# A change to a kernel

A Trainium2 kernel in Tile for eight cores. Each change is traced through the code before it is run; then its result is given, and at the end why.

## The inputs

From the reference program:

~~~python
D_MODEL = 1024
BATCH = 1
SEQ = 128
DEPTH = 2
DEC_BATCH = 1
DEC_SEQ = 1024
PAST_LEN = 128
GRID_W = 64
N_MIXERS = 2
N_FNET = (DEPTH + 1) // 2
N_HGRN = DEPTH // 2
FNET_GROUPS = 4
FNET_GROUP_DIM = D_MODEL // FNET_GROUPS
HGRN_EXPAND = 128
HGRN_HEADS = D_MODEL // HGRN_EXPAND
HGRN_DK = HGRN_EXPAND
HGRN_DV = D_MODEL // HGRN_HEADS
CHUNK = 32
D_FF = 4 * D_MODEL
N_MOD = 6
EPS = 1e-6
POS_BASE = 10000.0
kernel_name = "hybrid_fnet_hgrn2_diffusion_step"
_drawn_inputs = setup_float32
def setup_float32(seed: int = 0) -> dict:
    key = jax.random.key(0)
    ks = jax.random.split(key, 20)
    f32 = jnp.float32
    nrm = lambda k, s, sc: jax.random.normal(k, s, f32) * sc
    return {
        "x_prompt": nrm(ks[0], (BATCH, SEQ, D_MODEL), 1.0),
        "x_sample": nrm(ks[1], (DEC_BATCH, DEC_SEQ, D_MODEL), 1.0),
        "state_hgrn": nrm(ks[2], (DEC_BATCH, N_HGRN, 2, HGRN_HEADS, HGRN_DK, HGRN_DV), 0.5),
        "c": nrm(ks[3], (DEC_BATCH, D_MODEL), 1.0),
        "c_ctx": nrm(ks[4], (D_MODEL,), 1.0),
        "ada_w": nrm(ks[5], (DEPTH, D_MODEL, N_MOD * D_MODEL), 0.5 * D_MODEL ** -0.5),
        "ada_b": nrm(ks[6], (DEPTH, N_MOD * D_MODEL), 0.02),
        "norm_mix": 1.0 + nrm(ks[7], (DEPTH, D_MODEL), 0.05),
        "norm_mlp": 1.0 + nrm(ks[8], (DEPTH, D_MODEL), 0.05),
        "fnet_wo": nrm(ks[9], (N_FNET, D_MODEL, D_MODEL), D_MODEL ** -0.5),
        "hgrn_w_in": nrm(ks[10], (N_HGRN, D_MODEL, 5 * D_MODEL), D_MODEL ** -0.5),
        "hgrn_lb": nrm(ks[11], (2, DEPTH, D_MODEL), 1.0),
        "hgrn_norm": 1.0 + nrm(ks[12], (N_HGRN, HGRN_DV), 0.05),
        "hgrn_wo": nrm(ks[13], (N_HGRN, D_MODEL, D_MODEL), D_MODEL ** -0.5),
        "mlp_w1": nrm(ks[14], (DEPTH, D_MODEL, D_FF), D_MODEL ** -0.5),
        "mlp_w2": nrm(ks[15], (DEPTH, D_FF, D_MODEL), D_FF ** -0.5),
        "norm_final": 1.0 + nrm(ks[16], (D_MODEL,), 0.05),
    }
def setup_float32(seed=0):
    import zlib
    import numpy as np
    out = dict(_drawn_inputs(seed))
    spreads = {}
    factors = {'state_hgrn': 8.0, 'hgrn_norm': 7.179}
    for name, (base, spread) in spreads.items():
        noise = np.random.default_rng([zlib.crc32(name.encode()), seed]).standard_normal(out[name].shape)
        drawn = base * np.exp(spread * noise) if base else spread * noise
        out[name] = __import__('jax').numpy.asarray(drawn.astype(out[name].dtype))
    for name, factor in factors.items():
        out[name] = (out[name] * factor).astype(out[name].dtype)
    return out
def setup_inputs():
    return {k: jnp.asarray(v).astype(jnp.bfloat16) for k, v in setup_float32(0).items()}
~~~

## The kernel

This version passes the check below. Parts that the changes do not touch are left out, as marked.

~~~python
import math
import numpy as np
import ml_dtypes
import concourse.bass as bass
from concourse import mybir
BF = mybir.dt.bfloat16
F32 = mybir.dt.float32
AF = mybir.ActivationFunctionType
OP = mybir.AluOpType
G8 = [list(range(8))]
D = 1024
EPS = 1e-6
# ... lines 13 to 25 left out
def _consts():
# ... lines 27 to 42 left out
    rows = n_tok // GW
    q = d // 4
    omega = 1.0 / (10000.0 ** (np.arange(q, dtype=np.float32) / q))
    r = np.arange(rows, dtype=np.float32)[:, None] * omega[None]
# ... lines 47 to 49 left out
    pos = np.concatenate([np.broadcast_to(er[:, None], (rows, GW, d // 2)),
                          np.broadcast_to(ec[None], (rows, GW, d // 2))], -1).reshape(n_tok, d)
# ... lines 52 to 68 left out
HALF = {"A": (0, 64, ((0, 64, 0),)), "B": (64, 144, ((64, 128, 0), (128, 144, 1))), "F": (0, 144, ((0, 128, 0), (128, 144, 1)))}
R = 8
N = 1152
FDO = {1: 432, 2: 540, 3: 612}
FXO = {4: 648, 8: 684, 12: 756}
class Kernel:
    def __init__(self, tc, ins, outs):
# ... lines 76 to 79 left out
        self.sync, self.vec, self.act, self.gp, self.pe = nc.sync, nc.vector, nc.scalar, nc.gpsimd, nc.tensor
        self.uid = 0
    def ps(self, tag, dt=F32):
        self.uid += 1
        return self.psp.tile([128, 512 if dt == F32 else 1024], dt, name=f"ps{self.uid}", tag=tag, bufs={"acc": 3, "psh": 3, "psn": 2}[tag])
    def dep(self, a, b):
        self.tc.add_manual_dep(a.ins, b.ins.name, mybir.DependencyInfo(mybir.DependencyClass.Sync, mybir.DependencyReason.DATA), reason="order loads")
    def load(self, i, pool=None):
# ... lines 88 to 90 left out
        t = self.wp.tile([128, 4096], BF, name=f"wr{i}", tag="wr", bufs=R) if pool is None else pool.tile([128, 4096], BF, name=f"wr{i}")
# ... lines 92 to 95 left out
        self.ld.append(ins)
        self.chunks[i] = v
    def consumed(self, i):
        if self.hold is not None:
            self.hold.append(i + R)
        else:
            self.load(i + R)
    def bcast(self, pairs, outs_, waits=True):
        tc = self.tc
        with tc.collective(replica_groups=G8, shared_outs=outs_, sems=len(pairs)) as cc:
            incs = []
            for n, grp in enumerate(pairs):
                inc = 0
                for dst, src, kind, pat in grp:
                    inc += cc.remote_dma_broadcast_einops(dst, src, remote_sem=cc.sems[n], **{kind: pat})
                incs.append(inc)
            for n, grp in enumerate(pairs):
                w = cc.wait_inc(cc.sems[n], incs[n], acquire=[g[0] for g in grp])
        return w
    def warm(self, n):
        ps = self.ps("acc")
        for _ in range(n):
            self.pe.matmul(ps[:], lhsT=self.ident, rhs=self.cm[:, 1:5, :], start=True, stop=True)
    def mod_rows(self, n, adw, rows):
        for i in range(2 * n):
            ps = self.ps("psh")
            for j in range(2):
                b = 2 * i + j
                self.pe.matmul(ps[32 * j:32 * j + 32, :], lhsT=self.scb[:], rhs=adw(b // 4, b % 4), start=True, stop=True, tile_position=(0, 32 * j), skip_group_check=True)
            ev = (self.vec.tensor_copy if i % 2 == 0 and n > 1 else self.act.copy)(rows[:, i, :], ps[0:64, :])
        return ev
    def mod_pairs(self, recv, rows):
        return [(recv[0:16, j, :, :].rearrange("p i f -> p (i f)"), rows[32 * j:32 * j + 2, :, :].rearrange("p i f -> p (i f)"), "repeat", "R p f -> S (R p) f") for j in range(2)]
    def mod_cols(self, l, i0, n, recv):
        pst = self.ps("psh")
        ps = pst[:, 0:32 * n].rearrange("p (t c) -> p t c", c=2)
        for t in range(16 * n):
            b, q = t // 4, t % 4
            self.pe.matmul(ps[:, t, :], lhsT=recv[:, b % 2, b // 2, q * 128:(q + 1) * 128], rhs=self.sel[:], start=True, stop=True)
        modT, vec, gT = self.modT[l], self.vec, self.gT
        vec.tensor_copy(modT[:, 16 * i0:16 * (i0 + n), :], ps)
        if i0 == 0:
            for p in range(2):
                vec.scalar_tensor_tensor(out=self.Am[l][:, :, p], in0=modT[:, 8:16, p], scalar=1.0, in1=gT[:, :, l], op0=OP.add, op1=OP.mult)
        if i0 + n == 3:
            for p in range(2):
                vec.scalar_tensor_tensor(out=self.Af[l][:, :, p], in0=modT[:, 32:40, p], scalar=1.0, in1=gT[:, :, 2 + l], op0=OP.add, op1=OP.mult)
    def stat_mm(self, psn, half, c):
        lo, hi, _ = HALF[half]
        self.pe.matmul(psn[:, 0:hi - lo], lhsT=self.ones1k, rhs=self.sqT[:, c, lo:hi], start=(c == 0), stop=(c == 7), skip_group_check=True)
    def resid_sq(self, acc, half, l, g0, c):
        lo, hi, pieces = HALF[half]
# ... lines 148 to 150 left out
    def rstd(self, psn, half):
        lo, hi, _ = HALF[half]
        self.act.activation(out=self.rr[:, lo:hi], in_=psn[:, 0:hi - lo], func=AF.Ln, bias=self.epst[:])
        self.act.activation(out=self.rr[:, lo:hi], in_=self.rr[:, lo:hi], func=AF.Exp, scale=-0.5)
    def apply_mod(self, half, A, l, sh0, dst):
        lo, hi, pieces = HALF[half]
# ... lines 157 to 160 left out
        for k0 in (0, 4):
            ks = slice(k0, k0 + 4)
            self.vec.tensor_tensor(out=u[:, ks, :], in0=self.xT[:, ks, lo:hi], in1=self.rr[:, lo:hi].unsqueeze(1).to_broadcast([128, 4, w]), op=OP.mult)
            if w > 64:
                up = u[:, ks, w - 16:w]
                b16 = lambda x: x.unsqueeze(2).to_broadcast([128, 4, 16])
                self.gp.tensor_tensor(out=up, in0=up, in1=b16(A[:, ks, 1]), op=OP.mult)
                self.gp.tensor_tensor(out=dst(slice(k0, k0 + 4))[:, :, w - 16:w], in0=up, in1=b16(modT[:, sh0 + k0:sh0 + k0 + 4, 1]), op=OP.add)
            a, b, p = pieces[0]
            for k in range(k0, k0 + 4):
                if k in ka:
                    self.act.activation(out=dst(k)[:, 0:b - a], in_=u[:, k, 0:b - a], func=AF.Identity, scale=A[:, k, 0:1], bias=modT[:, sh0 + k, 0:1])
                else:
                    self.vec.tensor_scalar(out=dst(k)[:, 0:b - a], in0=u[:, k, 0:b - a], scalar1=A[:, k, 0:1], scalar2=modT[:, sh0 + k, 0:1], op0=OP.mult, op1=OP.add)
    def proj_out(self, w0, rhs_of, l, mid=None):
        psn = self.ps("psn")
        for c in range(8):
# ... lines 178 to 180 left out
            if c:
                self.stat_mm(psn, "F", c - 1)
# ... lines 183 to 185 left out
        self.stat_mm(psn, "F", 7)
        self.consumed(w0)
        self.consumed(w0 + 1)
        self.rstd(psn, "F")
    def mlp(self, l, after_w1, after, mid=None):
        pe, act, vec = self.pe, self.act, self.vec
        w0 = 18 * l + 2
        hT = self.hT[:].rearrange("p (k t) -> p k t", k=8)
        self.apply_mod("F", self.Af[l], l, 24, lambda k: hT[:, k])
        hid = self.hid
        for j0 in range(0, 32, 3):
            n = min(3, 32 - j0)
            pst = self.ps("psh")
            ps = pst[:, 0:3 * NT].rearrange("p (a t) -> p a t", a=3)
            for jj in range(n):
                j = j0 + jj
                for k in range(8):
                    pe.matmul(ps[:, jj, :], lhsT=self.chunks[w0 + j // 4][:, k, (j % 4) * 128:(j % 4 + 1) * 128], rhs=hT[:, k, :], start=(k == 0), stop=(k == 7))
                if j % 4 == 3:
                    self.consumed(w0 + j // 4)
            r = self.pp.tile([128, 3, NT], BF, name="relu", tag="relu", bufs=2)
# ... lines 207 to 209 left out
        psn = {"A": self.ps("psn"), "B": self.ps("psn")}
        pend = None
        seq = [("A", 0), ("A", 1), ("B", 0), ("A", 2), ("B", 1), ("A", 3), ("B", 2), ("B", 3)] if l == 0 else [("A", 0), ("A", 1), ("A", 2), ("B", 0), ("A", 3), ("B", 1), ("B", 2), ("B", 3)]
        pT = {}
        def flush(psn_, half, c):
            if l == 0:
                self.stat_mm(psn_, half, c)
            else:
                lo, hi, _ = HALF[half]
                w = hi - lo
                self.pe.matmul(psn_[0:w, 0:1], lhsT=self.sqT[:, c, lo:hi], rhs=self.ones1k[:, 0:1], start=(c == 0), stop=(c == 7), skip_group_check=True)
                self.pe.transpose(pT[half][0:w, c * 128:(c + 1) * 128], self.u[:, 8 * lo + c * w:8 * lo + (c + 1) * w], self.ident)
        for n, (half, q) in enumerate(seq):
            lo, hi, _ = HALF[half]
            w = hi - lo
            if l == 1 and half not in pT:
                pT[half] = self.ps("psh", BF)
            for c in (2 * q, 2 * q + 1):
# ... lines 228 to 232 left out
                self.resid_sq(acc, half, l, 40, c)
                if l == 1:
                    act.activation(out=self.u[:, 8 * lo + c * w:8 * lo + (c + 1) * w], in_=self.xT[:, c, lo:hi], func=AF.Copy, scale=self.gT[:, c, 4:5])
                if l == 1 and pend and pend[1] == "A" and pend[2] == 7:
                    after(psn["A"], "A", pT.get("A"))
                pend = (psn[half], half, c)
                if l == 0 and half == "A" and c == 7:
                    flush(*pend)
                    after(psn["A"], "A", None)
                    pend = None
            if half == "B":
# ... lines 244 to 248 left out
        after(psn["B"], "B", pT.get("B"))
    def run(self):
        tc = self.tc
        with tc.sbuf_pool(name="pers", bufs=1) as self.pp, tc.psum_pool(name="ps", bufs=1) as self.psp:
            with tc.sbuf_pool(name="wpool", bufs=1) as self.wp:
                self.setup()
                self.fnet()
                with tc.sbuf_pool(name="hg", bufs=1, reuse_waits="tile") as self.hp:
                    self.hgrn()
                with tc.sbuf_pool(name="wp2", bufs=1, reuse_waits="tile") as wp2, tc.sbuf_pool(name="fin", bufs=1, reuse_waits="tile") as self.fin:
# ... lines 259 to 261 left out
    def setup(self):
        nc, ins, I, pp = self.nc, self.ins, self.I, self.pp
        sync, act, vec, gp = self.sync, self.act, self.vec, self.gp
# ... lines 265 to 278 left out
        self.ident, self.ones1k, self.ones128, self.mask_f, self.mask_b = (cm[:, i, :] for i in range(5))
# ... lines 280 to 288 left out
        self.hT = T([128, 8 * NT], BF, "hT")
# ... lines 290 to 293 left out
        self.stf = T([128, 2, 128], BF, "stf")
    def fnet(self):
        tc, nc, ins, I, pid = self.tc, self.nc, self.ins, self.I, self.pid
        sync, act, vec, gp, pe = self.sync, self.act, self.vec, self.gp, self.pe
        ident = self.ident
        with tc.sbuf_pool(name="fnet", bufs=1) as fp:
# ... lines 300 to 308 left out
            rows = fp.tile([64, 6, 512], BF, name="rows")
# ... lines 310 to 318 left out
            gp.dma_start(out=self.rowsg[0:2, :], in_=ins["norm_mix"][:, :])
            gp.dma_start(out=self.rowsg[2:4, :], in_=ins["norm_mlp"][:, :])
            gp.dma_start(out=self.rowsg[4:5, :], in_=ins["norm_final"][:].rearrange("(a f) -> a f", a=1))
            gp.dma_start(out=self.sel[:], in_=I["sel"][:, :])
            gp.dma_start(out=recv[16:17, :, :, :], in_=ins["ada_b"][0:1, :].rearrange("a (i j f) -> a j i f", i=6, j=2))
            gp.dma_start(out=self.lbr[:], in_=ins["hgrn_lb"][:, :, :].rearrange("a b f -> (a b) f"))
            gp.dma_start(out=self.gnr[:], in_=ins["hgrn_norm"][:, :])
# ... lines 326 to 338 left out
            act.activation(out=rst[:], in_=ssq[:], func=AF.Ln, scale=1 / 1024, bias=self.epst[:])
            rexp = act.activation(out=rst[:], in_=rst[:], func=AF.Exp, scale=-0.5)
# ... lines 341 to 348 left out
            self.bcast([[(rcol[:], rst[:, 0:1], "repeat", "R p f -> S p R f"), (rcolp[:], rst[0:16, 1:2], "repeat", "R p f -> S (R p) f")]], [rcol[:], rcolp[:]])
            xcs = fp.tile([128, 8, 128], BF, name="xcs")
            vec.tensor_tensor(out=xcs[:], in0=xc[:, 0:8, :], in1=posC[:], op=OP.add)
            pst = self.ps("psh", BF)
            pst2 = self.ps("psh", BF)
            for k in range(8):
                pe.transpose(pst[:, k * 128:(k + 1) * 128], xs[:, k * 128:(k + 1) * 128], ident)
                pe.transpose(pst2[:, k * 16:(k + 1) * 16], xp[:, k * 128:(k + 1) * 128], ident[0:16, 0:16])
            psg = self.ps("psn")
            for k in range(8):
                pe.matmul(psg[:, k * 5:k * 5 + 5], lhsT=self.rowsg[:, k * 128:(k + 1) * 128], rhs=ident[0:5, 0:5], start=True, stop=True)
            act.copy(self.xT[:, :, 0:128], pst[:].rearrange("p (k t) -> p k t", k=8))
            act.copy(self.xT[:, :, 128:NT], pst2[:, 0:128].rearrange("p (k t) -> p k t", k=8))
            act.copy(self.gT[:], psg[:, 0:40].rearrange("p (k t) -> p k t", k=8))
            act.activation(out=Tt[:, :, 256:384], in_=Tt[:, :, 0:128], func=AF.Copy, scale=-1.0)
# ... lines 364 to 381 left out
            for o, s, sc in ((2, 0, rt), (3, 0, -rt), (4, 1, rt), (5, 1, -rt)):
                vec.scalar_tensor_tensor(out=Y[:, o, :], in0=pq[:, s, :], scalar=sc, in1=ab[:, 4 + 2 * s, :], op0=OP.mult, op1=OP.add)
# ... lines 384 to 387 left out
            for n_ev, m1 in enumerate((8, 2, 6, 0, 4, 1, 7, 3, 5)):
                pz = self.ps(("psh", "acc")[n_ev % 2])
# ... lines 390 to 401 left out
                (vec.tensor_copy if n_ev % 2 else act.copy)(dst.rearrange("p d c u -> p c d u"), src)
            ev = self.mod_rows(3, lambda i, j: adw[i][:, j * 512:(j + 1) * 512], rows)
# ... lines 404 to 408 left out
            self.bcast([[(fl(Zr), fl(Z), "rearrange", "R p S f -> S p R f")], self.mod_pairs(recv, rows)], [Zr[:], recv[:]])
            self.mod_cols(0, 0, 3, recv)
            AF0 = fp.tile([128, 8, 2], F32, name="AF0")
            dc = fp.tile([128, 8, 2], F32, name="dc")
            for p, (L, nrm) in enumerate(((1024, 1 / 512.0), (128, 1 / math.sqrt(128 * 256.0)))):
# ... lines 414 to 417 left out
            for k in range(8):
                vec.tensor_scalar(out=U[:, k, :, 0:128], in0=Zr[:, k, :, 0:128], scalar1=AF0[:, k, 0:1], scalar2=None, op0=OP.mult)
                act.activation(out=U[:, k, :, 128:NT], in_=Zr[:, k, :, 128:NT], func=AF.Identity, scale=AF0[:, k, 1:2])
# ... lines 421 to 423 left out
            for g in range(4):
                g2 = slice(2 * g, 2 * g + 2)
                pst = self.ps("psh")
                px = pst[:, 0:2 * NT].rearrange("p (o t) -> p o t", o=2)
                for o in range(2):
                    i = 0
                    for kb in range(2):
                        for cs in range(2):
                            pe.matmul(px[:, o, :], lhsT=CD[:, kb, cs, o * 128:(o + 1) * 128], rhs=U[:, 2 * g + kb, cs, :], start=(i == 0), stop=(i == 3))
                            i += 1
                (act.copy if g % 2 else vec.tensor_copy)(mix[:, g2, :], px)
            self.proj_out(0, lambda k: mix[:, k, :], 0)
    def hgrn(self):
        tc, nc, ins, outs, pid = self.tc, self.nc, self.ins, self.outs, self.pid
        sync, act, vec, gp, pe = self.sync, self.act, self.vec, self.gp, self.pe
        hp, ident = self.hp, self.ident
        sig = [hp.tile([128, N], F32, name=f"sig{d}") for d in range(2)]
        kk = [hp.tile([128, N], BF, name=f"kk{d}") for d in range(2)]
        Bc = [hp.tile([128, N + 1], F32, name=f"B{d}") for d in range(2)]
        qs = hp.tile([128, N], BF, name="qs")
        sg = hp.tile([128, N], BF, name="sg")
        v = hp.tile([128, 9, 128], BF, name="v")
        S0 = hp.tile([128, 2, 128], BF, name="S0")
        stf = self.stf
        lbc = hp.tile([128, 5], F32, name="lbc")
        small = hp.tile([128, 6, 2], F32, name="small")
        hf = self.hid[:].rearrange("p a b -> p (a b)").bitcast(F32)
        Fd = [hf[:, 0:864], hf[:, 864:1728]]
        FEd = [hp.tile([128, 864, 2], BF, name=f"FE{d}") for d in range(2)]
        da = [hp.tile([128, 9], F32, name=f"da{d}") for d in range(2)]
# ... lines 454 to 460 stand in the diff
            t["K4"] = pool.tile([128, 36, 160], BF, name=f"K4{d}")
            t["KX"] = pool.tile([128, 9, 4, 128], BF, name=f"KX{d}")
            return t
        ss = [scan_set(hp, 0), None]
        gp.memset(ss[0]["K4"][:], 0.0)
        gp.memset(ss[0]["KX"][:], 0.0)
        hpp_ctx = tc.sbuf_pool(name="hgp", bufs=1, reuse_waits="tile")
        hpp = hpp_ctx.__enter__()
        win = hpp.tile([128, 8, 5, 128], BF, name="win")
        hall = hpp.tile([128, 9216], BF, name="hall")
# ... lines 471 to 488 stand in the diff
            for s in (1, 2, 0, 4, 3):
                sync.dma_start(out=win[:, :, s, :], in_=ins["hgrn_w_in"][0, :, bass.ds(pid * 128 + s * 1024, 128)].rearrange("(k p) c -> p k c", p=128))
            self.hold = []
            sync.dma_start(out=S0[:], in_=ins["state_hgrn"][0, 0, :, 0, :, :].rearrange("d p f -> p d f"))
        def mid():
            self.mod_cols(1, 0, 1, recv1)
            pl = self.ps("acc")
            pe.matmul(pl[:, 0:4], lhsT=self.lbr[:], rhs=ident[0:4, 0:4], start=True, stop=True)
            pe.matmul(pl[:, 4:5], lhsT=self.gnr[:], rhs=ident[0:1, 0:1], start=True, stop=True)
# ... lines 498 to 513 stand in the diff
        th, hb, hbn, bf = (small[:, i, :] for i in range(4))
        lv = lbc[:, 0:4].rearrange("p (d e) -> p d e", e=2)
        vec.tensor_tensor(out=th, in0=lv[:, :, 1], in1=lv[:, :, 0], op=OP.subtract)
        act.activation(out=th, in_=th, func=AF.Tanh, scale=0.5)
        vec.tensor_scalar(out=hb, in0=th, scalar1=-0.25, scalar2=0.25, op0=OP.mult, op1=OP.add)
        vec.tensor_scalar(out=hbn, in0=th, scalar1=0.25, scalar2=-0.25, op0=OP.mult, op1=OP.add)
# ... lines 520 to 526 stand in the diff
            n = 128 if c == "P" else 512
            for k in range(8):
                rhs = hA[:, :, k, :] if c == "A" else hB[:, :, k, 0:64] if c == "B" else hB[:, :, k, 64:80]
                pe.matmul(ps[:, 0:n], lhsT=win[:, k, s, :], rhs=rhs, start=(k == 0), stop=(k == 7))
            return ps
        def proj_ev(s, c, ps):
            dst, fn, sc = dsts[s]
            if c == "P":
                act.activation(out=dst[:, 1024:N], in_=ps[:, 0:128], func=fn, scale=sc)
            else:
                h = 0 if c == "A" else 64
# ... lines 538 to 544 stand in the diff
            proj(s, "P")
        act.preload_act_table_set("natural_log_exp_and_others")
        sub = lambda o, a, b: gp.tensor_tensor(out=o, in0=a, in1=b, op=OP.subtract)
        bc = lambda x, n, m: x.unsqueeze(2).to_broadcast([128, n, m])
        def prep1a(d):
            gp.memset(Bc[d][:, 0:1], 0.0)
            vec.tensor_scalar(out=kk[d][:], in0=sig[d][:], scalar1=hbn[:, d:d + 1], scalar2=hb[:, d:d + 1], op0=OP.mult, op1=OP.add)
            act.activation(out=sig[d][:], in_=sig[d][:], func=AF.Ln, scale=hb[:, d:d + 1], bias=bf[:, d:d + 1])
        def scan(d):
            B, lf = Bc[d], sig[d]
            vec.tensor_tensor_scan(out=B[:, 1:N + 1], data0=lf[:], data1=lf[:], initial=0.0, op0=OP.add, op1=OP.bypass)
        def rel(d):
            B = Bc[d]
            off = 1 - d
            mid = B[:, 4:N + 1:8]
            vec.tensor_tensor(out=sig[d][:].rearrange("p (a b) -> p a b", b=8), in0=B[:, off:off + N].rearrange("p (a b) -> p a b", b=8), in1=mid.unsqueeze(2).to_broadcast([128, 144, 8]), op=OP.subtract)
        def factors(d):
            fw = d == 0
            F = Fd[d]
            B = Bc[d]
            mid = B[:, 4:N + 1:8]
            midv = mid.rearrange("p (n b j) -> p n b j", b=4, j=4)
            mid16 = mid.rearrange("p (n j) -> p n j", j=16)
            mid4 = mid.rearrange("p (n j) -> p n j", j=4)
            e32 = (B[:, 0:N:32] if fw else B[:, 32:N + 1:32]).rearrange("p (n b) -> p n b", b=4)
            e32b = e32.unsqueeze(3).to_broadcast([128, 9, 4, 4])
            e128s = B[:, 0:N:128]
            e128e = B[:, 128:N + 1:128]
            qb, kb = (e128s, e128e) if fw else (e128e, e128s)
            FQ = F[:, 0:144].rearrange("p (n b j) -> p n b j", b=4, j=4)
            FS = F[:, 144:288].rearrange("p (n j) -> p n j", j=16)
            FK = F[:, 288:432].rearrange("p (n j) -> p n j", j=16)
            for dl in (1, 2, 3):
                o, n = FDO[dl], 4 - dl
                sub(F[:, o:o + 36 * n].rearrange("p (m c) -> p m c", c=n), mid4[:, :, dl:4], mid4[:, :, 0:4 - dl])
            for i in range(3):
                w = 4 * (i + 1)
                o = FXO[w]
                Fx = F[:, o:o + 9 * w].rearrange("p (n c) -> p n c", c=w)
                if fw:
                    sub(Fx, bc(e32[:, :, i + 1], 9, w), mid16[:, :, 0:w])
                else:
                    sub(Fx, mid16[:, :, 16 - w:16], bc(e32[:, :, 2 - i], 9, w))
            if fw:
                sub(FQ, midv, e32b)
                sub(FS, mid16, bc(qb, 9, 16))
                sub(FK, bc(kb, 9, 16), mid16)
            else:
                sub(FQ, e32b, midv)
                sub(FS, bc(qb, 9, 16), mid16)
                sub(FK, mid16, bc(kb, 9, 16))
# ... lines 596 to 606 stand in the diff
            t = ss[d]
            K4, KX = t["K4"], t["KX"]
            diag = K4[:].rearrange("p m (j y) -> p m j y", y=40)[:, :, :, 0:8]
            diagn = K4[:].rearrange("p (n m) y -> p n (m y)", n=9).rearrange("p n (j y) -> p n j y", y=40)[:, :, :, 0:8]
            p42 = lambda x: x.rearrange("p m j (v w) -> p m j v w", w=2)
            r84 = lambda x: x.rearrange("p (m j u) -> p m j u", j=4, u=8)
            def fac(o, m, n):
                return FEd[d][:, o:o + m * n, :].rearrange("p (m c) w -> p m c w", c=n).unsqueeze(3).to_broadcast([128, m, n, 4, 2])
            ops = []
            ops.append(lambda: mul(diag, r84(kk[d][:]), r84(E2d[d][:])))
            ops.append(lambda: mul(t["Qb"][:], qs[:], E1d[d][:]))
            for dl in (1, 2, 3):
                n = 4 - dl
                o0 = 32 * dl if fw else 8 * dl
                dst = K4[:, :, o0:o0 + 40 * n].rearrange("p m (j y) -> p m j y", y=40)[:, :, :, 0:8]
                src = diag[:, :, 0:n, :] if fw else diag[:, :, dl:4, :]
                ops.append(lambda dst=dst, src=src, dl=dl, n=n: mul(p42(dst), p42(src), fac(FDO[dl], 36, n)))
            for i in range(3):
                w = 4 * (i + 1)
                if fw:
                    dst, src = KX[:, :, i + 1, 0:8 * w], diagn[:, :, 0:w, :]
                else:
                    dst, src = KX[:, :, 2 - i, 128 - 8 * w:128], diagn[:, :, 16 - w:16, :]
                dst = dst.rearrange("p n (j u) -> p n j u", u=8)
                ops.append(lambda dst=dst, src=src, w=w: mul(p42(dst), p42(src), fac(FXO[w], 9, w)))
            ops.append(lambda: mul(p42(r84(t["K128"][:])), p42(diag), fac(288, 36, 4)))
            ops.append(lambda: mul(p42(r84(t["Q32"][:])), p42(r84(t["Qb"][:])), fac(0, 36, 4)))
            ops.append(lambda: mul(p42(r84(t["Q128"][:])), p42(r84(t["Qb"][:])), fac(144, 36, 4)))
            return [ops[i] for i in (0, 8, 2, 3, 4, 5, 6, 7, 1, 9, 10)]
        for d in range(2):
            prep1a(d)
        act.preload_act_table_set("silu_and_others")
        scan(0)
        factors(0)
# ... lines 641 to 659 stand in the diff
            ss[1] = scan_set(hs, 1)
            K4, KX = ss[1]["K4"], ss[1]["KX"]
            for j in range(3):
# ... lines 663 to 710 stand in the diff
            ovb = sig[0][:].bitcast(BF)
            ov = ovb[:, 0:N].rearrange("p (r t) -> p r t", r=8)
            ovr = ovb[:, N:2 * N].rearrange("p (r t) -> p r t", r=8)
            def epi_a(g):
                i = min(g) // 3
                sl = slice(3 * i, 3 * i + 3)
                pv = po[i][:, 0:384].rearrange("p (a b) -> p a b", a=3)
                act.activation(out=o2[:, sl, :], in_=pv, func=AF.Square)
                vec.scalar_tensor_tensor(out=og[:, sl, :], in0=pv, scalar=lbc[:, 4:5], in1=sgv[:, sl, :], op0=OP.mult, op1=OP.mult)
            def epi_b(g):
                i = min(g) // 3
                sl = slice(3 * i, 3 * i + 3)
                pm = self.ps("psn")
                pe.matmul(pm[:, 0:384], lhsT=self.ones128, rhs=o2[:, sl, :], start=True, stop=True)
                act.activation(out=pm[:, 0:384], in_=pm[:, 0:384], func=AF.Ln, bias=self.epst[:])
                act.activation(out=rh[:, sl, :], in_=pm[:, 0:384].rearrange("p (a b) -> p a b", a=3), func=AF.Exp, scale=-0.5)
                if i == 2:
                    mul(ov[:, 6:8, 0:128], og[:, 6:8, :], rh[:, 6:8, :])
# ... lines 729 to 743 stand in the diff
            epi_b(GB[1])
# ... lines 745 to 780 stand in the diff
        pe = self.pe
        ps = self.ps("psh")
        n0 = min(tiles)
        for n in tiles:
            o = (n - n0) * 128
            for i in range(4):
                pe.matmul(ps[:, o + 32 * i:o + 32 * i + 32], lhsT=t["KX"][:, n, i, :], rhs=t["Q32"][:, n * 128 + 32 * i:n * 128 + 32 * i + 32], start=(n == tiles[0] and i == 0), stop=False, skip_group_check=True)
        for n in tiles:
            o = (n - n0) * 128
            for b in range(4):
                for i in range(4):
                    cl = 32 * b + 8 * i
                    pe.matmul(ps[32 * b:32 * b + 32, o + cl:o + cl + 8], lhsT=t["K4"][:, 4 * n + b, 32 * i:32 * i + 32], rhs=t["Qb"][:, n * 128 + cl:n * 128 + cl + 8], start=False, stop=True, skip_group_check=True, tile_position=(0, 32 * b))
        return ps
    def sc_mask(self, hp, ps, mask):
        sm = hp.tile([128, 3, 128], BF, name="sm", tag="sm", bufs=2)
        self.vec.tensor_tensor(out=sm[:], in0=ps[:, 0:384].rearrange("p (a b) -> p a b", a=3), in1=mask.unsqueeze(1).to_broadcast([128, 3, 128]), op=OP.mult)
        return sm
    def po_mm(self, d, t, tiles, po, v, sm):
        pe = self.pe
        n0 = min(tiles)
# ... lines 802 to 808 stand in the diff
    def put_states(self):
        stall = self.fin.tile([128, 8, 2, 128], BF, name="stall")
        self.bcast([[(stall[:].rearrange("p r d f -> p r (d f)"), self.stf[:].rearrange("p d f -> p (d f)"), "repeat", "R p f -> S p R f")]], [stall[:]])
        for d in range(2):
            self.sync.dma_start(out=self.outs[2][0, 0, d, :, :, :].rearrange("r p f -> p r f"), in_=stall[:, :, d, :])
    def finish(self, psn, half, pt):
        tc, pe, act, vec, sync = self.tc, self.pe, self.act, self.vec, self.sync
        lo, hi, pieces = HALF[half]
        w = hi - lo
        fp = self.fin
        rs = fp.tile([128, 1], F32, name=f"rs{half}")
        act.activation(out=rs[0:w], in_=psn[0:w, 0:1], func=AF.Ln, bias=self.epst[0:w])
        act.activation(out=rs[0:w], in_=rs[0:w], func=AF.Exp, scale=-0.5)
        ys = fp.tile([80, D], BF, name=f"ys{half}")
        yall = fp.tile([80, 8, D], BF, name=f"yall{half}")
        vec.tensor_scalar(out=ys[0:w, 0:512], in0=pt[0:w, 0:512], scalar1=rs[0:w], scalar2=None, op0=OP.mult)
        act.activation(out=ys[0:w, 512:1024], in_=pt[0:w, 512:1024], func=AF.Copy, scale=rs[0:w])
        self.bcast([[(yall[0:w], ys[0:w], "repeat", "R p f -> S p R f")]], [yall[0:w]])
        o1 = self.outs[1][0, :, :].rearrange("(r p) f -> p r f", p=128)
        if half == "A":
            sync.dma_start(out=o1[0:64], in_=yall[0:64])
        else:
            sync.dma_start(out=o1[64:128], in_=yall[0:64])
            sync.dma_start(out=self.outs[0][0, :, :].rearrange("(r p) f -> p r f", p=16), in_=yall[64:80])
~~~

## The check

Each version is built for the chip and then run in the instruction-level simulator with its race detector on. The run must end, and the outputs must be finite and agree with the reference within bounds. A version can fail by a data race, a semaphore race, a deadlock, NaN or inf, wrong values, a read of memory that it has not written, or a refusal by the build. The simulator fills memory that was never written with NaN and refuses most reads of bytes that still belong to an earlier tile. Tile gives a tile its slot at its first write; tiles of one tag take their slots in the order in which the code first writes them, while other ready work may be reordered; a deadlock over slots is found when the kernel is built.

## Change 1, to the kernel above

~~~diff
--- before.py
+++ after.py
@@ -454,7 +454,7 @@
         E1d = [hp.tile([128, N], BF, name="E1"), self.u]
         E2d = [hp.tile([128, N], BF, name="E2"), self.sqT[:].rearrange("p a b -> p (a b)")]
         adw1 = hp.tile([128, 2048], BF, name="adw1_0", tag="adw1")
-        recv1 = hp.tile([17, 2, 2, 512], BF, name="recv1_0", tag="recv1")
+        recv1 = hp.tile([17, 2, 2, 512], BF, name="recv1_0", tag="recv1", bufs=2)
         rows1 = hp.tile([64, 2, 512], BF, name="rows1_0", tag="rows1")
         def scan_set(pool, d):
             t = {n: pool.tile([128, N], BF, name=f"{n}{d}") for n in ("Qb", "Q32", "Q128", "K128")}
@@ -471,18 +471,19 @@
         hA = hall[:, 0:4096].rearrange("p (r k t) -> p r k t", r=8, k=8)
         hB = hall[:, 4096:9216].rearrange("p (r k t) -> p r k t", r=8, k=8)
         hview = {"A": hA, "B": hB}
+        ar1, ar2 = [], []
         sync.dma_start(out=adw1[:], in_=ins["ada_w"][1, :, 0:2048])
         sync.dma_start(out=recv1[16:17, :, :, :], in_=ins["ada_b"][1:2, 0:2048].rearrange("a (i j f) -> a j i f", i=2, j=2))
         def mod1_load(p):
             a = hp.tile([128, 2048], BF, name=f"adw1_{p}", tag="adw1")
-            r = hp.tile([17, 2, 2, 512], BF, name=f"recv1_{p}", tag="recv1")
+            r = hp.tile([17, 2, 2, 512], BF, name=f"recv1_{p}", tag="recv1", bufs=2)
             sync.dma_start(out=a[:], in_=ins["ada_w"][1, :, p * 2048:(p + 1) * 2048])
             sync.dma_start(out=r[16:17, :, :, :], in_=ins["ada_b"][1:2, p * 2048:(p + 1) * 2048].rearrange("a (i j f) -> a j i f", i=2, j=2))
             return a, r
         def mod1_rows(p, ar):
             rows = hp.tile([64, 2, 512], BF, name=f"rows1_{p}", tag="rows1")
             self.mod_rows(1, lambda i, j: ar[0][:, j * 512:(j + 1) * 512], rows)
-            self.bcast([self.mod_pairs(ar[1], rows)], [ar[1][:]])
+            return lambda: self.bcast([self.mod_pairs(ar[1], rows)], [ar[1][:]])
         def after_w1():
             self.mod_rows(1, lambda i, j: adw1[:, j * 512:(j + 1) * 512], rows1)
             self.bcast([self.mod_pairs(recv1, rows1)], [recv1[:]])
@@ -498,16 +499,22 @@
             vec.tensor_copy(lbc[:], pl[:, 0:5])
         def after(psn, half, _):
             lo, hi, _ = HALF[half]
+            if half == "A":
+                ar1.extend(mod1_load(1))
             self.rstd(psn, half)
             src = self.hT[:, 8 * lo:8 * hi].rearrange("p (k t) -> p k t", k=8)
             self.apply_mod(half, self.Am[1], 1, 0, lambda k: src[:, k])
             dst = hview[half].rearrange("p r k t -> p r (k t)")
+            if half == "B":
+                send = mod1_rows(1, ar1)
             self.agw = self.bcast([[(dst, self.hT[:, 8 * lo:8 * hi], "repeat", "R p f -> S p R f")]], [dst])
+            if half == "B":
+                send()
         self.mlp(0, after_w1, after, mid)
         held, self.hold = self.hold, None
         self.ld.append(self.agw)
         self.ld.append(self.agw)
-        ar1 = mod1_load(1)
+        ar2.extend(mod1_load(2))
         for i in held:
             self.load(i)
         act.preload_act_table_set("silu_and_others")
@@ -520,7 +527,7 @@
         vec.tensor_scalar(out=bf, in0=th, scalar1=0.5, scalar2=0.5, op0=OP.mult, op1=OP.add)
         vec.tensor_scalar(out=bf, in0=bf, scalar1=FLOOR, scalar2=None, op0=OP.max)
         vec.tensor_tensor(out=bf, in0=bf, in1=hb, op=OP.add)
-        vT = hp.tile([128, 9, 128], BF, name="vT", tag="kT")[:].rearrange("p a b -> p (a b)")
+        vT = hp.tile([128, 9, 128], BF, name="vT", tag="kT1")[:].rearrange("p a b -> p (a b)")
         dsts = {3: (vT, AF.Copy, 1.0), 0: (qs, AF.Silu, 1.0), 4: (sg, AF.Silu, 1.0), 1: (sig[0], AF.Tanh, 0.5), 2: (sig[1], AF.Tanh, 0.5)}
         def proj_mm(s, c):
             ps = self.ps("psh")
@@ -538,7 +545,7 @@
                 act.activation(out=dst[:, 0:1024].rearrange("p (r t) -> p r t", r=8)[:, :, h:h + 64], in_=ps[:].rearrange("p (r t) -> p r t", r=8), func=fn, scale=sc)
         def proj(s, c):
             proj_ev(s, c, proj_mm(s, c))
-        for s in (1, 2, 0, 4):
+        for s in (1, 2, 0):
             proj(s, "A")
         for s in (1, 2):
             proj(s, "B")
@@ -596,11 +603,12 @@
             sub(da[d][:], e128e, e128s)
         def prep2_act(d):
             sgn = 1.0 if d == 0 else -1.0
-            act.activation(out=E2d[d][:], in_=sig[d][:], func=AF.Exp, scale=-sgn)
-            for a, b in ((0, 432), (432, 864)):
-                act.activation(out=FEd[d][:, a:b, :], in_=Fd[d][:, a:b].unsqueeze(2).to_broadcast([128, b - a, 2]), func=AF.Exp)
-            act.activation(out=E1d[d][:], in_=sig[d][:], func=AF.Exp, scale=sgn)
-            act.activation(out=da[d][:], in_=da[d][:], func=AF.Exp)
+            fe = lambda a, b: act.activation(out=FEd[d][:, a:b, :], in_=Fd[d][:, a:b].unsqueeze(2).to_broadcast([128, b - a, 2]), func=AF.Exp)
+            return [lambda: act.activation(out=E2d[d][:], in_=sig[d][:], func=AF.Exp, scale=-sgn),
+                    lambda: fe(0, 432),
+                    lambda: fe(432, 864),
+                    lambda: act.activation(out=E1d[d][:], in_=sig[d][:], func=AF.Exp, scale=sgn),
+                    lambda: act.activation(out=da[d][:], in_=da[d][:], func=AF.Exp)]
         mul = lambda o, a, b: vec.tensor_tensor(out=o, in0=a, in1=b, op=OP.mult)
         def prep2_dve(d):
             fw = d == 0
@@ -641,19 +649,31 @@
         rel(0)
         scan(1)
         factors(1)
+        rel(1)
+        proj(4, "A")
         for s in (0, 4):
             proj(s, "B")
             proj(s, "P")
+        self.mod_cols(1, 1, 1, ar1[1])
         act.preload_act_table_set("natural_log_exp_and_others")
-        prep2_act(0)
+        e0, e1 = prep2_act(0), prep2_act(1)
+        o0, o1 = prep2_dve(0), None
+        for e in e0:
+            e()
         for c in ("A", "B", "P"):
             proj(3, c)
-        for g in range(3):
+        for op in o0:
+            op()
+        e1[0]()
+        e1[2]()
+        kT0 = self.k_tr(hp, 0, ss[0], "psn")
+        for t0, t1 in ((0, 5), (5, 9)):
             pst = self.ps("psh", BF)
-            for i in range(3):
-                n = 3 * g + i
-                pe.transpose(pst[:, i * 128:(i + 1) * 128], vT[:, n * 128:(n + 1) * 128], ident)
-            act.copy(v[:, 3 * g:3 * g + 3, :], pst[:, 0:384].rearrange("p (a b) -> p a b", a=3))
+            for n in range(t0, t1):
+                pe.transpose(pst[:, (n - t0) * 128:(n - t0 + 1) * 128], vT[:, n * 128:(n + 1) * 128], ident)
+            act.copy(v[:, t0:t1, :], pst[:, 0:128 * (t1 - t0)].rearrange("p (a b) -> p a b", b=128))
+        for i in (1, 3, 4):
+            e1[i]()
         hpp_ctx.__exit__(None, None, None)
         po = [self.ps("acc") for _ in range(3)]
         with tc.sbuf_pool(name="hgs", bufs=1, reuse_waits="tile") as hs:
@@ -663,48 +683,52 @@
                 gp.memset(K4[:, :, 32 * (j + 1):32 * (j + 1) + 8 * (j + 1)], 0.0)
             for i in range(4):
                 gp.memset(KX[:, :, i, 0:32 * (i + 1)], 0.0)
-            o0, o1 = prep2_dve(0), prep2_dve(1)
+            o1 = prep2_dve(1)
+            o1 = {n: o1[i] for i, n in enumerate(("kd", "k128", "a", "b", "c", "d", "e", "f", "qb", "q32", "q128"))}
             GF = ((0, 1, 2), (3, 4, 5), (6, 7, 8))
             GB = ((8, 7, 6), (5, 4, 3), (2, 1, 0))
             sc = lambda d, g: self.sc_mm(ss[d], g)
             mk = lambda d, g, p: self.sc_mask(hp, p, self.mask_f if d == 0 else self.mask_b)
             pom = lambda d, g, sm: self.po_mm(d, ss[d], g, po[min(g) // 3], v, sm)
-            for op in o0[0:8]:
-                op()
-            rel(1)
-            for op in o0[8:]:
-                op()
-            ch0 = self.states(hp, 0, ss[0], v, S0, da[0], stf)
-            prep2_act(1)
             p0 = sc(0, GF[0])
+            for n in ("kd", "k128", "a", "b", "c", "d", "e", "f"):
+                o1[n]()
+            ch0 = self.states(hp, 0, ss[0], v, S0, da[0], stf, kT0)
             p1 = sc(0, GF[1])
-            for i in range(4):
-                ch0.pop(0)()
             s0 = mk(0, GF[0], p0)
-            for i in range(2):
-                ch0.pop(0)()
+            ch0[0]()
+            o1["qb"]()
+            kT1 = self.k_tr(hp, 1, ss[1], "psh")
+            ch0[1]()
+            o1["q32"]()
+            pom(0, GF[0], s0)
+            ch0[2]()
             s1 = mk(0, GF[1], p1)
-            for i in range(2):
-                ch0.pop(0)()
-            pom(0, GF[0], s0)
+            ch0[3]()
             p2 = sc(0, GF[2])
+            o1["q128"]()
+            ch0[4]()
             pom(0, GF[1], s1)
-            o1.pop(0)()
-            o1.pop(0)()
+            ch0[5]()
             s2 = mk(0, GF[2], p2)
-            ch1 = self.states(hp, 1, ss[1], v, S0, da[1], stf)
+            ch0[6]()
+            p0 = sc(1, GB[0])
+            ch1 = self.states(hp, 1, ss[1], v, S0, da[1], stf, kT1)
             pom(0, GF[2], s2)
-            for i in range(3):
-                o1.pop(0)()
-            mod1_rows(1, ar1)
-            while o1:
-                o1.pop(0)()
-                if ch1:
-                    ch1.pop(0)()
-            while ch1:
-                ch1.pop(0)()
-            self.mod_cols(1, 1, 1, ar1[1])
-            ar2 = mod1_load(2)
+            ch1[0]()
+            s0 = mk(1, GB[0], p0)
+            p1 = sc(1, GB[1])
+            for i in range(1, 3):
+                ch1[i]()
+            pom(1, GB[0], s0)
+            p2 = sc(1, GB[2])
+            s1 = mk(1, GB[1], p1)
+            for i in range(3, 5):
+                ch1[i]()
+            pom(1, GB[1], s1)
+            s2 = mk(1, GB[2], p2)
+            for i in range(5, 7):
+                ch1[i]()
             sgv = sg[:].rearrange("p (n t) -> p n t", n=9)
             flat9 = lambda x: x.rearrange("p (a b) -> p a b", a=9)
             o2, og, rh = flat9(self.hT[:]), flat9(self.u[:]), self.sqT[:].rearrange("p a b -> p (a b)").rearrange("p (a b) -> p a b", a=9)
@@ -729,15 +753,7 @@
                     mul(ov[:, :, 128:NT], og[:, 8, :].rearrange("p (r u) -> p r u", r=8), rh[:, 8, :].rearrange("p (r u) -> p r u", r=8))
                 else:
                     mul(ov[:, sl, 0:128], og[:, sl, :], rh[:, sl, :])
-            p0 = sc(1, GB[0])
-            s0 = mk(1, GB[0], p0)
-            p1 = sc(1, GB[1])
-            pom(1, GB[0], s0)
-            s1 = mk(1, GB[1], p1)
             epi_a(GB[0])
-            p2 = sc(1, GB[2])
-            pom(1, GB[1], s1)
-            s2 = mk(1, GB[2], p2)
             epi_a(GB[1])
             epi_b(GB[0])
             pom(1, GB[2], s2)
@@ -745,36 +761,35 @@
             epi_a(GB[2])
             epi_b(GB[2])
             self.bcast([[(ovr, ov, "rearrange", "R p S f -> S p R f")]], [ovr])
-            mod1_rows(2, ar2)
+            mod1_rows(2, ar2)()
             self.warm(10)
             self.proj_out(18, lambda k: ovr[:, k, :], 1, lambda: self.mod_cols(1, 2, 1, ar2[1]))
-    def states(self, hp, d, t, v, S0, da, stf):
-        pe, act, vec = self.pe, self.act, self.vec
-        kT = hp.tile([128, 9, 128], BF, name=f"kT{d}", tag="kT")
-        Sb = t["Sb"] = hp.tile([128, 8, 128], BF, name=f"Sb{d}", tag="Sb")
+    def k_tr(self, hp, d, t, tag):
+        kT = hp.tile([128, 8, 128], BF, name=f"kT{d}", tag=f"kT{d}")
+        order = [8] + (list(range(7)) if d == 0 else list(range(7, 0, -1)))
+        pk = self.ps(tag, BF)
+        for i, n in enumerate(order):
+            self.pe.transpose(pk[:, i * 128:(i + 1) * 128], t["K128"][:, n * 128:(n + 1) * 128], self.ident)
+        self.act.copy(kT[:], pk[:].rearrange("p (a b) -> p a b", a=8))
+        return kT
+    def states(self, hp, d, t, v, S0, da, stf, kT):
+        pe, act, vec, gp = self.pe, self.act, self.vec, self.gp
+        Sb = hp.tile([128, 8, 128], BF, name=f"Sb{d}", tag=f"Sb{d}")
         order = list(range(8)) if d == 0 else list(range(7, -1, -1))
-        for g in range(3):
-            pk = self.ps("psn", BF)
-            for i in range(3):
-                n = 3 * g + i
-                pe.transpose(pk[:, i * 128:(i + 1) * 128], t["K128"][:, n * 128:(n + 1) * 128], self.ident)
-            act.copy(kT[:, 3 * g:3 * g + 3, :], pk[:, 0:384].rearrange("p (a b) -> p a b", a=3))
+        t["Sb"] = lambda n: S0[:, d, :] if n == order[0] else Sb[:, n, :]
         pS = [self.ps("psn") for _ in range(2)]
         sl = lambda i: pS[i // 4][:, (i % 4) * 128:(i % 4 + 1) * 128]
         for i, n in enumerate([8] + order[:-1]):
-            pe.matmul(sl(i), lhsT=kT[:, n, :], rhs=v[:, n, :], start=(i % 4 == 0), stop=True, skip_group_check=True)
+            pe.matmul(sl(i), lhsT=kT[:, i, :], rhs=v[:, n, :], start=(i % 4 == 0), stop=True, skip_group_check=True)
         steps = []
         hf = self.hid[:].rearrange("p a b -> p (a b)").bitcast(F32)
         sf = lambda i: hf[:, 1728 + 128 * (i % 4):1856 + 128 * (i % 4)]
-        def first():
-            act.copy(Sb[:, order[0], :], S0[:, d, :])
-            act.copy(stf[:, d, :], sl(0))
-        steps.append(first)
+        act.copy(stf[:, d, :], sl(0))
         for i in range(1, 8):
             def step(i=i, n=order[i - 1]):
                 prev = S0[:, d, :] if i == 1 else sf(i - 1)
                 vec.scalar_tensor_tensor(out=sf(i), in0=prev, scalar=da[:, n:n + 1], in1=sl(i), op0=OP.mult, op1=OP.add)
-                act.copy(Sb[:, order[i], :], sf(i))
+                gp.tensor_copy(Sb[:, order[i], :], sf(i))
             steps.append(step)
         return steps
     def sc_mm(self, t, tiles):
@@ -802,7 +817,7 @@
         for n in tiles:
             o = (n - n0) * 128
             if n < 8:
-                pe.matmul(po[:, o:o + 128], lhsT=t["Sb"][:, n, :], rhs=t["Q128"][:, n * 128:(n + 1) * 128], start=(d == 0 and n == tiles[0]), stop=False, skip_group_check=True)
+                pe.matmul(po[:, o:o + 128], lhsT=t["Sb"](n), rhs=t["Q128"][:, n * 128:(n + 1) * 128], start=(d == 0 and n == tiles[0]), stop=False, skip_group_check=True)
         for n in tiles:
             o = (n - n0) * 128
             pe.matmul(po[:, o:o + 128], lhsT=v[:, n, :], rhs=sm[:, n - n0, :], start=False, stop=(d == 1), skip_group_check=True)
~~~

### Trace

1. The hunks in order.
 - `recv1` gets `bufs=2`.
 - Lists `ar1, ar2` are added; `mod1_load` matches; `mod1_rows` returns its broadcast as a lambda.
 - `after` loads part 1 on half A and computes and sends it on half B; `ar2` is loaded after the mlp.
 - `vT` moves from tag `kT` to `kT1`.
 - `proj(4, "A")` moves later.
 - `prep2_act` returns lambdas.
 - `rel(1)`, `mod_cols(1, 1, 1, ...)`, all `o0` operations and all of `e1` move ahead of `hpp_ctx.__exit__`; `v` is transposed in groups of 5 and 4.
 - The scan schedule is rewritten, and the backward scores join it.
 - `k_tr` is split from `states`; tags become `kT0`, `kT1`, `Sb0`, `Sb1`; `S0` replaces one Sb entry; the Sb copies go to GpSimd.
 - `po_mm` calls `t["Sb"](n)`.

2. Part 1 traffic. `adw1_1` has one slot, so its DMA waits for the reads of `adw1_0` in `after_w1`, assuming the left-out call precedes `after`. `recv1_1` takes the second slot. `adw1_2` waits for the matmuls of `mod1_rows(1, ar1)`, emitted in `after("B")` before `ar2.extend(mod1_load(2))`. `recv1_2` needs the slot of `recv1_0`, whose reader is `mid()` inside `mlp`. `rows1_1` waits for the first broadcast. The order of broadcasts is the same on every core: hA, hB, part 1. `ar1.extend` receives the pair (a, r), so `ar[0]` and `ar[1]` hold. No cycle.

3. Does `mod_cols(1, 1, 1, ar1[1])` read received bytes? `send()` ran in `after("B")` with `acquire` on recv; row 16 came from the `ada_b` DMA. It writes modT 16:32 only; i0 = 1 and i0 + n = 2, so neither Am nor Af is rebuilt. Closed.

4. Names. `mul` is defined before `prep2_dve(0)` is called, and `t = ss[d]` is read at the call: `ss[0]` exists, and `prep2_dve(1)` is called after `ss[1] = scan_set(hs, 1)`. The returned order (0, 8, 2, 3, 4, 5, 6, 7, 1, 9, 10) matches the eleven names kd, k128, a to f, qb, q32, q128.

5. Are the exponentials ready? `e1[0]` and `e1[2]`, then `e1[1]`, `e1[3]`, `e1[4]` all precede o1. Both halves of `FEd[1]` are written, as are sqT (E2) and u (E1). `rel(1)` follows `scan(1)`, which read `sig[1]`. `proj(4, "A")` still precedes the natural-log table preload, and hall is still open. The og and rh writes into u and sqT come after qb and kd have read them. Closed.

6. `k_tr` indices. For d=0 the order is 8, 0..6; `states` walks `[8] + order[:-1]`, the same. For d=1 both are 8, 7..1. So `kT[:, i, :]` pairs with `v[:, n, :]`. Eight bf16 transposes fill 8·128·2 = 2048 bytes, one bank; the group of five takes 1280 bytes.

7. Sb readers. Step i is `ch[i-1]` and writes order[i].
 - Forward: `pom(0, GF[0])` needs tiles 1 and 2, from `ch0[0]` and `ch0[1]`, both before it. GF[1] needs 3..5 from `ch0[2..4]`, emitted. GF[2] needs 6 and 7 from `ch0[5]` and `ch0[6]`, emitted.
 - Backward: GB[0] reads S0 for tile 7 and `ch1[0]` for 6. GB[1] reads 5, 4, 3 from `ch1[1..3]`. GB[2] reads 2, 1, 0 from `ch1[4..6]`.
 All are emitted first.

8. PSUM and sm slots. psn (2): kT0's pk, then ch0's two pS, then ch1's two, written after `ch0[6]` is emitted; `pm` follows `ch1[6]`. psh (3): p0, p1, kT1's pk, then p2 after `s0` frees p0; the backward p0 follows `s2`. sm (2): s2 follows `pom(0, GF[0])`; the backward s0 follows `pom(0, GF[1])`; s1 follows `pom(0, GF[2])`. kT1 waits for vT's transposes, already emitted. No cycle.

9. Operands. `gp.tensor_copy(Sb[...], sf(i))` reads hid in SBUF and writes SBUF, so GpSimd's lack of a PSUM port is respected. The step's one PSUM tensor is `sl(i)`. sf ends at 1856 + 384 = 2240 of 2304 floats. Sharing sf between directions is plain tile access that is tracked.

10. Space. Growth: recv1 second slot 2·2·512·2 = 4096; kT0 2048 (kT1 stays at vT's 2304); second Sb 2048. That is 8192 bytes. Does it fit? Bytes per partition, with 32-byte padding, before the change, pool hp:
 - sig 9216, kk 4608, B 2·4640 = 9280: 23104
 - qs, sg, v 6912; S0 512; lbc and small 96: 30624
 - FE 6912; da 128; E1 and E2 4608: 42272
 - adw1 4096, recv1 4096, rows1 2048: 52512
 - set 0: 4·2304 + 11520 + 9216 = 29952: 82464
 - kT 2304, Sb 2048, sm 1536: 88352
 The hs set is 29952 (hpp's win 10240 + hall 18432 = 28672 is smaller): 118304. The wr ring is 8·8192 = 65536: 183840.

11. Persistent tiles whose size the printed lines fix, at the least: hT 2304, u 2304, sqT 2304, xT 2304, hid 9216 (32 × 144 bf16), relu 2·864 = 1728, cm 5·256 = 1280, stf 512. Sum 21952. Before: 205792. The Trainium skill's SBUF page gives about 208 KiB usable after the descriptor scratch, so about 7,000 bytes remained for modT, Am, Af, rr, gT, scb, sel, lbr, gnr, rowsg and others, most of whose declarations are left out. The passing version is consistent with that limit.

12. After: 205792 + 8192 = 213984, which is about 1,200 above about 212,800 before any of those others. lbr and gnr are 128 columns wide (512 bytes together), and rowsg is at least 1024 columns (2048) if persistent. Can any tag be absent at the peak? hs lives inside hp, and hp inside wpool and pers; every listed tag belongs to one of the four open pools. The vT/kT1 sharing and the eight-entry kT do not recover the 8192. The doubt is the builder's exact scratch reservation, which the printed lines do not set.

13. Weighing. Data flow, slot order, PSUM banks and operand legality close, the riskiest being Sb through `t["Sb"](n)`, closed by the order of `ch0` and `ch1`. What remains open is the SBUF total: on the stated capacity the four nested pools do not fit by about 1 to 5 KiB, and that would be met at build time, before any run. The forecast is a refusal for lack of space, with the reservation size as the main reason it could still pass.

Verdict before the run: the build refuses it (chance of passing: 44 in 100).

### Result

The version was refused by the build.

~~~text
ValueError: Not enough space for pool "hgp" with 28 kb per partition, max_allocated=0 in MemoryType.SB. There was 21.46875 kb per partition left
Pool allocated at kernel.py:515
~~~

## Trying a fix

Step 12 found this overflow. "hgp" is its 28672-byte win/hall pool; 21.46875 kb left is 21984 bytes, 6688 short. "hgs" would be 7968 short. The tiles of four late tags can reuse slots of FE0, E1, E2 and B1, dead by then in this order, recovering 8448.

~~~diff
--- before.py
+++ after.py
@@ -440,5 +440,5 @@
         sig = [hp.tile([128, N], F32, name=f"sig{d}") for d in range(2)]
         kk = [hp.tile([128, N], BF, name=f"kk{d}") for d in range(2)]
-        Bc = [hp.tile([128, N + 1], F32, name=f"B{d}") for d in range(2)]
+        Bc = [hp.tile([128, N + 1], F32, name=f"B{d}", tag=("B0", "kT1")[d]) for d in range(2)]
         qs = hp.tile([128, N], BF, name="qs")
         sg = hp.tile([128, N], BF, name="sg")
@@ -450,8 +450,8 @@
         hf = self.hid[:].rearrange("p a b -> p (a b)").bitcast(F32)
         Fd = [hf[:, 0:864], hf[:, 864:1728]]
-        FEd = [hp.tile([128, 864, 2], BF, name=f"FE{d}") for d in range(2)]
+        FEd = [hp.tile([128, 864, 2], BF, name=f"FE{d}", tag=("Sb1", "FE1")[d]) for d in range(2)]
         da = [hp.tile([128, 9], F32, name=f"da{d}") for d in range(2)]
-        E1d = [hp.tile([128, N], BF, name="E1"), self.u]
-        E2d = [hp.tile([128, N], BF, name="E2"), self.sqT[:].rearrange("p a b -> p (a b)")]
+        E1d = [hp.tile([128, N], BF, name="E1", tag="Sb0"), self.u]
+        E2d = [hp.tile([128, N], BF, name="E2", tag="kT0"), self.sqT[:].rearrange("p a b -> p (a b)")]
         adw1 = hp.tile([128, 2048], BF, name="adw1_0", tag="adw1")
         recv1 = hp.tile([17, 2, 2, 512], BF, name="recv1_0", tag="recv1", bufs=2)
~~~

Free space becomes 30432 bytes: enough for 28672 and for the later 29952, with 480 spare. B1's readers precede vT and then kT1; E2's precede kT0; E1's and FE0's precede Sb0 and Sb1. Each slot wait points backward, so no cycle is expected. The risk is a second fault in the rewritten scan or the part-1 traffic that the build refusal hid. Chance of passing: 80 in 100.

The patched version passed the check.

The build accepts the pools, and the simulated run meets no second fault; the patched version was not run on a chip. The patch cures the shortage: the old and the new tile of each shared tag use the same bytes at different times. Step 12 totals the `hgs` peak only; the build stopped earlier, at `hgp`, which needs 1280 bytes less. All of the change stays. It adds waits: `vT` now waits for the last use of `B1`, and the Sb and kT tiles wait likewise. By the forecast's count 480 bytes remain in `hgs`.

## Why change 1 failed

The rule is in the message: a pool must fit in the bytes per partition that the open pools leave. A tag of `hp` keeps its slots while `hgp` and later `hgs` are open inside it, even when its tile is dead, and `recv1` with 17 partitions still costs its bytes on all 128.

Before the change one slot of `recv1`, one `kT` and one `Sb` left 30176 bytes, room for both inner pools in turn, with 224 to spare for the larger.

On a chip. The build refuses this version, so no program exists and nothing reaches a chip.

The trace in hindsight. The verdict was right. Steps 10 and 12 decided it: 4096 + 2048 + 2048 bytes of growth against a nearly full SBUF.

Step 13 is false in "by about 1 to 5 KiB": at the `hgs` peak that step 12 totals, the message's figure gives 7968 bytes, about 7.8 KiB.

Step 11 rested partly on left-out declarations, such as the dtypes of `xT` and `u`, and step 12 on the scratch reservation; the message makes both unnecessary by giving the free bytes. The patched version keeps the instruction order and the two slots of `recv1`, and it passed, which supports the ordering findings of steps 2 to 9, though its added slot waits leave the changed version itself untested.

To carry over. When a change adds slots or splits a shared tag in a pool that stays open, add the growth in bytes and compare it with the room left for each pool opened inside it, the first one included.
